# A change to a kernel

A Trainium2 kernel in Tile. Each change is traced through the code before it is run; then its result is given, and at the end why.

## The inputs

From the reference program:

~~~python
D_MODEL = 1024
BATCH = 1
SEQ = 256
DEPTH = 1
CHUNK = 64
A_HEADS = 8
A_LATENT = 128
IDX_HEADS = 8
IDX_DIM = 64
TOPK_KEYS_MAX = 256
A_QBLOCK = 64
REL_BUCKETS = 32
REL_MAX_DIST = 128
SSM_D_INNER = 1024
SSM_HEADDIM = 64
SSM_HEADS = SSM_D_INNER // SSM_HEADDIM
SSM_GROUPS = 4
SSM_STATE = 128
SSM_CONV = 4
SSM_CONV_DIM = SSM_D_INNER + 2 * SSM_GROUPS * SSM_STATE
DT_MIN = 0.001
DT_MAX = 0.1
N_EXPERTS = 32
TOPK_EXPERTS = 4
D_FF_EXPERT = D_MODEL
SWIGLU_LIMIT = 7.0
SWIGLU_ALPHA = 1.702
MOE_BLOCK = 256
DEEPNORM_ALPHA = (2.0 * DEPTH) ** 0.25
DEEPNORM_BETA = (8.0 * DEPTH) ** -0.25
LN_EPS = 1e-5
IN_SPLITS = (A_HEADS * A_LATENT, A_LATENT, IDX_HEADS * IDX_DIM, IDX_DIM, IDX_HEADS,
             SSM_D_INNER, SSM_CONV_DIM, SSM_HEADS, D_MODEL, D_MODEL)
D_IN_PROJ = sum(IN_SPLITS)
kernel_name = "hybrid_dsa_ssd_moe_streaming_block"
~~~

The reference program's inputs, by name, type and shape:

~~~text
x: float32 [1, 256, 1024]
c: float32 [1, 1024]
w_mod: float32 [1, 1024, 6144]
b_mod: float32 [1, 6144]
w_in: float32 [1, 1024, 6872]
kv_norm_w: float32 [1, 128]
idx_k_norm_w: float32 [1, 64]
idx_k_norm_b: float32 [1, 64]
rel_bias: float32 [32, 8]
conv_w: float32 [1, 4, 2048]
conv_b: float32 [1, 2048]
dt_bias: float32 [1, 16]
a_log: float32 [1, 16]
d_skip: float32 [1, 16]
ssm_norm_w: float32 [1, 1024]
w_proj_a: float32 [1, 1024, 1024]
w_proj_b: float32 [1, 1024, 1024]
w_out: float32 [1, 1024, 1024]
ln1_g: float32 [1, 1024]
ln1_b: float32 [1, 1024]
w_router: float32 [1, 1024, 32]
b_router: float32 [1, 32]
w1: float32 [1, 32, 1024, 2048]
b1: float32 [1, 32, 2048]
w2: float32 [1, 32, 1024, 1024]
b2: float32 [1, 32, 1024]
ln2_g: float32 [1, 1024]
ln2_b: float32 [1, 1024]
~~~

## The kernel

This version passes the check below. Parts that the changes do not touch are left out, as marked.

~~~python
import math
from contextlib import ExitStack
import numpy as np
import concourse.bass as bass
import concourse.tile as tile
from concourse import mybir
from concourse._compat import with_exitstack
F32 = mybir.dt.float32
F32R = mybir.dt.float32r
BF = mybir.dt.bfloat16
I32 = mybir.dt.int32
AF = mybir.ActivationFunctionType
OP = mybir.AluOpType
# ... lines 14 to 18 left out
KD = 8
NH = 8
NE = 32
# ... lines 22 to 52 left out
T = 32
M = 64
FULL = 3 * M
# ... lines 56 to 81 left out
def kernel_body(ctx, tc, A, out, dbg=None):
# ... lines 83 to 86 left out
    V = nc.vector
    G = nc.gpsimd
    def dump(name, ap):
        if dbg is not None and (dbg is True or name in dbg):
# ... lines 91 to 102 left out
    ps = fstack.enter_context(tc.tile_pool(name="fps", bufs=1, space=PSUM))
# ... lines 104 to 121 left out
    iota32 = cst[:, 256:384]
    iota64 = cst[:, 384:512]
# ... lines 124 to 146 left out
        V.bn_aggr(out=mv[:, 0:2], in_=st)
        act(mv[:, 2:3], mv[:, 1:2], AF.Sqrt, bias=epst)
        V.reciprocal(out=mv[:, 3:4], in_=mv[:, 2:3])
# ... lines 150 to 152 left out
    def b8(nm, dt=F32):
        return b8f(nm, dt).rearrange("p (k s) -> p k s", k=KD)
# ... lines 155 to 169 left out
    cT = fp.tile([P, KD], F32, name="cT")
# ... lines 171 to 184 left out
    def mod_step_v(part, k):
# ... lines 186 to 194 left out
        if k == KD - 1:
# ... lines 196 to 199 left out
    def mod_step(part, k, w=None):
# ... lines 201 to 203 left out
        for j in range(4):
            mm(mps[part][32 * j:32 * j + 32, :], lhsT=cT[:, k:k + 1].to_broadcast([P, 32]),
               rhs=w[:, 0, j * 512:(j + 1) * 512], start=(k == 0), stop=(k == KD - 1), skip_group_check=True)
    def mod_done(part):
        mrow = bms.pop()
        V.tensor_tensor(mrow, mps[part], mrow, op=OP.add)
# ... lines 210 to 239 left out
        V.tensor_tensor(bm, o, bm, op=OP.add)
# ... lines 241 to 261 left out
    def w_parts():
        return [mgp.tile([P, KD * P], F32R, name=nm, bufs=3) for nm in ("wh", "wl")]
# ... lines 264 to 268 left out
    def half_prod(t, h, parts, ns=(0, 1, 2)):
        wh, wl = parts
        for n, (w, u) in enumerate(((wh, uTh), (wh, uTl), (wl, uTh))):
            if n not in ns:
                continue
            for i in range(4):
                k = 4 * h + i
                for a in range(2):
                    mm(t[:, a * S:(a + 1) * S], lhsT=w[:, i, a * P:(a + 1) * P], rhs=u[:, k, :],
                       start=False, stop=(k == KD - 1 and n == 2), skip_group_check=True)
# ... lines 279 to 323 left out
    wik = b8f("wik")[:, 0:KD * 112].rearrange("p (k n) -> p k n", k=KD)
# ... lines 325 to 354 left out
    def split_w(src, m=P):
        wh, wl = (v[:, 0:KD * m].rearrange("p (k m) -> p k m", k=KD) for v in w_parts())
# ... lines 357 to 359 left out
    def prod(o, src, xh, xl, m=P, parts=None):
        wh, wl = parts or split_w(src, m)
        for k in range(KD):
            for i, (a, b) in enumerate(((wh, xh), (wh, xl), (wl, xh))):
                mm(o, lhsT=a[:, k, :], rhs=b[:, k, :], start=(k == 0 and i == 0), stop=(k == KD - 1 and i == 2),
# ... lines 365 to 432 left out
    V.tensor_scalar(flat(x_t), flat(x_t), ALPHA, None, op0=OP.mult)
# ... lines 434 to 436 left out
    xs = b8("xs")
    bc = b8("bc")
    def conv_block(b, t):
        o = (xs if b < 8 else bc)[:, b % 8, :]
# ... lines 441 to 475 left out
    act(flat(xs), flat(xs), AF.Silu)
# ... lines 477 to 497 left out
    V.reciprocal(out=dtmp[:, 2, :], in_=dtmp[:, 2, :])
# ... lines 499 to 532 left out
    for i, tt in enumerate((0, 1, 1)):
# ... lines 534 to 543 left out
    dump("xs", xs)
    dump("bc", bc)
    xdt = b8f("xdt").rearrange("p (a b) -> p a b", a=2)
    for tt in range(2):
        for hf in range(2):
            t = ptr()
            for i in range(4):
                tr(t[:, i * P:(i + 1) * P], xs[:, hf * 4 + i, tt * P:(tt + 1) * P], ident)
# ... lines 552 to 588 left out
    def kv_chain(tt):
# ... lines 590 to 596 left out
        V.reciprocal(out=st[:, 3:4], in_=st[:, 2:3])
# ... lines 598 to 604 left out
        V.tensor_scalar(wq[:, tt, :], t[:, 64:72], float(np.float32(8.0 ** -0.5)), 0.125, op0=OP.mult, op1=OP.mult)
# ... lines 606 to 623 left out
        (V if pr in F9 else G).tensor_tensor(yv, yv, zt, op=OP.mult)
    cbs, lms = {}, {}
    def ssd_a(b):
# ... lines 627 to 634 left out
        for hh in range(2):
# ... lines 636 to 641 left out
            for i, bias in enumerate((ncs[:, 0, h:h + 1], suf[:, h:h + 1], ncs[:, 1, h:h + 1])):
# ... lines 643 to 645 left out
    def ssd_b(b):
# ... lines 647 to 654 left out
        V.scalar_tensor_tensor(yT[:, b, :], xs[:, b, :], dskip[:, b:b + 1], yps[:, 0:S], op0=OP.mult, op1=OP.add)
    msteps = [(part, k) for part in (1, 2) for k in range(KD)]
    mdone = []
    def m_step():
        if mdone:
            mod_done(mdone.pop())
        if msteps:
# ... lines 662 to 665 left out
            if k == KD - 1:
# ... lines 667 to 753 left out
        V.reciprocal(out=rst, in_=rst)
# ... lines 755 to 766 left out
    def p_gate(cg, pr, mid=None):
        t = pair(slab(cg + pr * 256), mid)
        sg = w512("sg")
        act(sg, t, AF.Sigmoid)
        sgs[cg, pr] = sg
    mob = b8("mob")
    mgTh = mgp.tile([P, UNIT], F32R, name="mgTh", tag="mgT1").rearrange("p (k s) -> p k s", k=KD)
    mgTl = mgp.tile([P, UNIT], F32R, name="mgTl", tag="mgT2").rearrange("p (k s) -> p k s", k=KD)
    def p_merge(cg, pr):
# ... lines 776 to 782 left out
        sg = sgs[cg, pr]
        mo = flat(mob[:, 2 * pr:2 * pr + 2, :])
        if cg == C_GB:
            V.tensor_tensor(mo, sg, t, op=OP.mult)
        else:
            V.tensor_tensor(sg, sg, t, op=OP.mult)
            V.tensor_tensor(mo, mo, sg, op=OP.add)
            split(mo, flat(mgTh[:, 2 * pr:2 * pr + 2, :]), flat(mgTl[:, 2 * pr:2 * pr + 2, :]))
    PTs, lgs = {}, {}
    def att_a(tt, hg):
# ... lines 793 to 805 left out
        V.tensor_reduce(out=sm[:, 0, 0:per], in_=lgv, axis=AX.X, op=OP.max, negate=True)
        for i in range(per):
            act(lgv[:, i, :], lgv[:, i, :], AF.Exp, bias=sm[:, 0, i:i + 1], accum_out=sm[:, 1, i:i + 1])
        V.reciprocal(out=sm[:, 2, 0:per], in_=sm[:, 1, 0:per])
# ... lines 810 to 878 left out
    wt = {}
    nl = [0]
    def load_b2():
        wt["b2"] = ring2()[0:32, 0:D]
        nc.sync.dma_start(wt["b2"], A["b2"][0])
    def load_fin():
        wt["fin"] = ring2()[0:3, 0:D]
        for r, v in enumerate((mod_rows(2, 2)[0:1, :], A["ln2_g"], A["ln2_b"])):
            nc.sync.dma_start(wt["fin"][r:r + 1, :], v)
    def load_unit(i, blk):
        e, j = divmod(i, 12)
        if j < KD:
# ... lines 891 to 894 left out
            wt[i] = t.rearrange("p (g c) -> p g c", g=2)
        elif e < NE - 1:
            q = j - KD
            wt[i] = load_rows(w2[e, q * 256:(q + 1) * 256, :], ring2)
        else:
            nh, kg = divmod(j - KD, 2)
            wt[i] = load_rows(w2[e, kg * 512:(kg + 1) * 512, nh * 512:(nh + 1) * 512], ring2)
    loads = [lambda blk, i=i: load_unit(i, blk) for i in range(12 * NE)]
    loads.insert(12 * (NE - 1), lambda blk: load_fin())
    loads.insert(12 * (NE - 2), lambda blk: load_b2())
    def load_more(n, blk=None):
        for _ in range(n):
            if loads:
                loads.pop(0)(blk)
# ... lines 909 to 911 left out
    wrt = rwt[:, 0:S].rearrange("p (k e) -> p k e", k=KD)
    wrm = lnp.tile([P, KD, NE], F32, name="wrm")
    nc.scalar.dma_start(wrt, A["w_router"][0].rearrange("(k p) e -> p k e", p=P))
    ws = rwt[:, 256:384].rearrange("p (j e) -> p j e", j=4)
    wsb = lnp.tile([P, 4, NE], F32, name="wsb")
    wv4 = rwt[:, 384:416].rearrange("p (j k) -> p j k", j=4)
    sc2 = const.tile([P, KD], F32, name="sc2")
# ... lines 919 to 922 left out
    for i, nm in enumerate(("ln1_g", "ln1_b")):
        nc.scalar.dma_start(gbr[8 * i:8 * i + 8, :], A[nm][0].rearrange("(k c) -> k c", c=P))
    gbT = prmT[:, 88:104].rearrange("p (g k) -> p g k", g=2)
    def router_weights():
# ... lines 927 to 934 left out
        for j in range(4):
            V.tensor_tensor(wrm, wrt, wv4[:, j, :].unsqueeze(2).to_broadcast([P, KD, NE]), op=OP.mult)
            V.tensor_reduce(out=ws[:, j, :], in_=wrm.rearrange("p k e -> p e k"), axis=AX.X, op=OP.add)
        t = pm()
        mm(t[:, 0:4 * NE], lhsT=ones, rhs=flat(ws), start=True, stop=True)
        V.tensor_copy(flat(wsb), t[:, 0:4 * NE])
# ... lines 941 to 968 left out
    load_more(EARLY, last_slab[0])
# ... lines 970 to 972 left out
    ps = rstack.enter_context(tc.tile_pool(name="ops", bufs=1, space=PSUM, reuse_waits="tile"))
    l36 = const.tile([P, 2, 36], F32, name="l36")
    mskb = const.tile([P, 2, NE], BF, name="mskb")
# ... lines 976 to 982 left out
    def out_mm(tt, hf, k, wh, wl, cs=slice(0, 512)):
        ts = slice(tt * P, (tt + 1) * P)
        for i, (x, w) in enumerate(((mgTh, wh), (mgTl, wh), (mgTh, wl))):
            j = mm(po[tt][hf][:, cs], lhsT=x[:, k, ts], rhs=w[:, cs], start=(k == 0 and i == 0),
                   stop=(k == KD - 1 and i == 2), skip_group_check=True)
# ... lines 988 to 996 left out
    xT2 = b8f("x1T").rearrange("p (t k s) -> p t k s", t=2, k=KD)
    lgt = lnp.tile([P, 2, 2, NE], F32, name="lgt")
# ... lines 999 to 1006 left out
    def sv(f, *a, **k):
        return seq("V", f(*a, **k))
    def sa(*a, **k):
        return seq("A", act(*a, **k))
    def spe(f, *a, **k):
        return seq("T", f(*a, **k))
# ... lines 1013 to 1023 left out
    def route_mm(tt, ks):
        for k in ks:
            spe(mm, prt[tt][:, 0:NE], lhsT=xT2[:, tt, k, :], rhs=wrm[:, k, :], start=(k == 0),
                stop=(k == KD - 1), skip_group_check=True)
    def aggr(mv, st):
        sv(V.bn_aggr, out=mv[:, 0:2], in_=st)
        sa(mv[:, 2:3], mv[:, 1:2], AF.Sqrt, bias=epst)
    def stats_rs(mv, nb=True):
        sv(V.reciprocal, out=mv[:, 3:4], in_=mv[:, 2:3])
        sv(V.scalar_tensor_tensor, mv[:, 4:5], mv[:, 0:1], -1.0, mv[:, 3:4], op0=OP.mult, op1=OP.mult)
    def norm_a(tt, c0, c1):
        r = x_t[:, tt, c0:c1]
        sv(V.scalar_tensor_tensor, r, r, mv1[tt][:, 0:1], l1g[:, c0:c1], op0=OP.subtract, op1=OP.mult)
    def norm_b(tt, c0, c1):
        r = x_t[:, tt, c0:c1]
        sv(V.scalar_tensor_tensor, r, r, mv1[tt][:, 3:4], l1b[:, c0:c1], op0=OP.mult, op1=OP.add)
# ... lines 1040 to 1044 left out
    def bn2(tt, i):
        sv(V.bn_stats, out=stb[tt][:, i, :], in_=x_t[:, tt, i * 512:(i + 1) * 512])
    def logit_a(tt):
        sv(V.scalar_tensor_tensor, lgt[:, tt, 0, :], wsb[:, 3, :], mv1[tt][:, 4:5], wsb[:, 2, :], op0=OP.mult, op1=OP.add)
    def logit_b(tt):
        sv(V.scalar_tensor_tensor, lgt[:, tt, 0, :], prt[tt][:, 0:NE], mv1[tt][:, 3:4], lgt[:, tt, 0, :],
           op0=OP.mult, op1=OP.add)
    def logit_c(tt):
        mv = mv2[tt]
        sv(V.tensor_scalar, mv[:, 5:6], mv[:, 0:1], -1.0, None, op0=OP.mult)
        sv(V.scalar_tensor_tensor, lgt[:, tt, 1, :], wsb[:, 1, :], mv[:, 5:6], lgt[:, tt, 0, :], op0=OP.mult, op1=OP.add)
# ... lines 1056 to 1060 left out
    def top4():
        l, m8 = [l36[:, tt, 0:NE] for tt in range(2)], [rm8[:, tt, :] for tt in range(2)]
        rk = [lnp.tile([P, 36], F32, name="rk", bufs=2) for _ in range(2)]
        for tt in range(2):
            sv(V.scalar_tensor_tensor, l[tt], lgt[:, tt, 1, :], mv2[tt][:, 3:4], wsb[:, 0, :], op0=OP.mult, op1=OP.add)
        for tt in range(2):
            sv(V.max, out=m8[tt], in_=l[tt])
        for tt in range(2):
            sv(V.tensor_copy, m8[tt][:, 4:8], l36[:, tt, 32:36])
        for tt in range(2):
            sv(V.match_replace, out=rk[tt], in_to_replace=m8[tt], in_values=l36[:, tt, :], imm_value=GONE)
        for tt in range(2):
            sv(V.tensor_scalar, mskb[:, tt, :], rk[tt][:, 0:NE], -2e38, None, op0=OP.is_lt)
# ... lines 1074 to 1094 left out
    def add_a(tt, c0, c1):
        sv(V.tensor_tensor, lo[:, D + c0:D + c1], po[tt][1][:, c0 - 512:c1 - 512], g1b[:, c0:c1], op=OP.mult)
        sv(V.tensor_tensor, x_t[:, tt, c0:c1], x_t[:, tt, c0:c1], lo[:, D + c0:D + c1], op=OP.add)
    def bn1(tt, c0, c1):
        for c in range(c0 // 256, c1 // 256):
            sv(V.bn_stats, out=st1[:, tt, c, :], in_=x_t[:, tt, c * 256:(c + 1) * 256])
    def last_mm(tt, cs):
        for k in range(KD):
            wh, wl = wos[k // 2]
            j = out_mm(tt, 1, k, wh[:, k % 2, :], wl[:, k % 2, :], cs)
        order["T"] = j.ins.name
    last_mm(0, slice(0, 512))
    t0 = route_turn(0, 0, 4)
    add_a(0, 512, 1024)
    bn1(0, 512, 1024)
    route_copy(0, 0, 4, t0)
    aggr(mv1[0], st1[:, 0])
    last_mm(1, slice(0, 256))
    t0 = route_turn(0, 4, 4)
    route_copy(0, 4, 4, t0)
    norm_a(0, 0, NA)
    stats_rs(mv1[0])
    norm_g(0, NA)
    add_a(1, 512, 768)
    norm_b(0, 0, NA)
    bn1(1, 512, 768)
    bn2(0, 0)
    last_mm(1, slice(256, 512))
    add_a(1, 768, 1024)
    bn1(1, 768, 1024)
    t1 = route_turn(1, 0, 4)
    route_copy(1, 0, 4, t1)
    route_mm(0, range(WARM[1]))
    dummies(WARM[0])
    t1 = route_turn(1, 4, 4)
    route_mm(0, range(WARM[1], 8))
    aggr(mv1[1], st1[:, 1])
    route_copy(1, 4, 4, t1)
    bn2(0, 1)
    norm_a(1, 0, NB)
    aggr(mv2[0], stb[0])
    stats_rs(mv1[1])
    norm_g(1, NB)
    logit_a(0)
    norm_b(1, 0, NB)
    logit_b(0)
    stats_rs(mv2[0])
    bn2(1, 0)
    second_apply(0)
    route_mm(1, range(8))
    dummies(WARM[2])
    logit_a(1)
    logit_c(0)
    logit_b(1)
    bn2(1, 1)
    aggr(mv2[1], stb[1])
    logit_c(1)
    stats_rs(mv2[1])
    second_apply(1)
    top4()
    dump("x1", x_t)
    dump("n2", n2)
    rstack.close()
    mstack.close()
    mp = ctx.enter_context(tc.tile_pool(name="moe", bufs=1, side="right", reuse_waits="tile"))
    ps = ctx.enter_context(tc.tile_pool(name="mps", bufs=1, space=PSUM, reuse_waits="tile"))
    load_more(NR - EARLY)
    acc = [[ps.tile([P, 512], F32, name="acc%d%d" % (tt, hf)) for hf in range(2)] for tt in range(2)]
    X = [ps.tile([P, 512], F32, name="px%d" % i) for i in range(2)]
    Y = [ps.tile([P, 512], F32, name="py%d" % i) for i in range(2)]
    gates = mp.tile([P, 2, NE], F32, name="gates")
    posm = mp.tile([P, 2, NE], F32, name="posm")
    gp = mp.tile([P, 2, NE, 3], BF, name="gp")
    cnt = mp.tile([P, NE + 1], I32, name="cnt")
    trsb = mp.tile([P, P], BF, name="trsb")
    G.tensor_copy(trsb, trs)
    selc = mp.tile([96, NE], BF, name="selc")
    for j in range(3):
        G.tensor_copy(selc[32 * j:32 * j + 32, :], ident[0:32, 0:32])
    t = X[0]
    spe(mm, t[:, 0:32], lhsT=trsb, rhs=mskb[:, 0, :], start=True, stop=True, skip_group_check=True)
    spe(mm, t[:, 32:64], lhsT=trsb, rhs=mskb[:, 1, :], start=True, stop=False, skip_group_check=True)
    spe(mm, t[:, 32:64], lhsT=onesb, rhs=mskb[:, 0, :], start=False, stop=True, skip_group_check=True)
    spe(mm, t[:, 64:96], lhsT=onesb, rhs=mskb[:, 0, :], start=True, stop=False, skip_group_check=True)
    spe(mm, t[:, 64:96], lhsT=onesb, rhs=mskb[:, 1, :], start=False, stop=True, skip_group_check=True)
    for tt in range(2):
        for nh in range(2):
            spe(mm, acc[tt][nh], lhsT=zb, rhs=identb[:, None, :].to_broadcast([P, 4, P]), start=True, stop=False,
                skip_group_check=True)
    pw = Y[1]
    dummies(WARM[4])
# ... lines 1186 to 1191 stand in the diff
    dump("cnt", cnt)
    def buf(nm, shape, dt=F32, bufs=1, tag=None):
        return mp.tile([P] + shape, dt, name=nm, tag=tag or nm, bufs=bufs)
    def wide(nm, dt=F32):
        return buf(nm, [512], dt, 4, "t2k")
    def act_tiles(spare):
        return (wide("go"), wide("so")) if spare else (buf("gu", [512]), buf("sgm", [256]))
    aT = buf("aT", [256])
# ... lines 1200 to 1206 stand in the diff
                V.tensor_scalar(oh[:, tt, :], io, float(base), posm[:, tt, e:e + 1], op0=OP.add, op1=OP.is_equal)
            else:
                V.tensor_scalar(oh[:, tt, :], io, posm[:, tt, e:e + 1], None, op0=OP.is_equal)
    def gather(oh, x, k0, t, m):
        n = 512 // m
        for i in range(n):
            for tt in range(2):
                mm(t[:, i * m:(i + 1) * m], lhsT=n2[:, tt, cut(k0 + i)], rhs=oh[:, tt, :], start=(tt == 0),
                   stop=(tt == 1), skip_group_check=True)
        ks = slice(k0, k0 + n)
        o = x[:, ks, :]
        V.tensor_tensor(o, t.rearrange("p (a s) -> p a s", a=n), sc2[:, ks].unsqueeze(2).to_broadcast([P, n, m]),
                        op=OP.mult)
        G.tensor_tensor(o, o, sh2[:, ks].unsqueeze(2).to_broadcast([P, n, m]), op=OP.add)
    def slots(e, oh, t, nm, bufs):
        sT, gs = buf("sT" + nm, [2, P], F32R, bufs), buf("gs" + nm, [1], F32, bufs)
        tb = t.bitcast(BF)
        for tt in range(2):
            tr(tb[:, tt * P:(tt + 1) * P], oh[:, tt, :], identb)
        for tt in range(2):
            mm(t[:, 256:259], lhsT=oh[:, tt, :], rhs=gp[:, tt, e, :], start=(tt == 0), stop=(tt == 1),
               skip_group_check=True)
        V.tensor_copy(flat(sT), tb[:, 0:256])
        V.tensor_reduce(out=gs, in_=t[:, 256:259], axis=AX.X, op=OP.add)
        return sT, gs
    def swiglu(h, spare=False):
        (gu, sg), w = act_tiles(spare), 256
        gt, ut = gu[:, 0:w], gu[:, w:2 * w]
        V.tensor_scalar(gt, h[:, 0:w], SWIGLU_LIMIT, None, op0=OP.min)
        sg = sg[:, 0:w]
        act(sg, gt, AF.Sigmoid, scale=SWIGLU_ALPHA)
        V.tensor_scalar(ut, h[:, w:2 * w], -SWIGLU_LIMIT, SWIGLU_LIMIT, op0=OP.max, op1=OP.min)
        V.scalar_tensor_tensor(ut, ut, 1.0, gt, op0=OP.add, op1=OP.mult)
        V.tensor_tensor(ut, ut, sg, op=OP.mult)
        return ut
    def first_bias(e, h, m):
        for c in range(4):
            t, j = h[c * m // P], c * m % P
            mm(t[j:j + m, :], lhsT=selc[:, e:e + 1].to_broadcast([96, m]), rhs=b1v[:, :, c * 256:c * 256 + 256],
               start=True, stop=False, skip_group_check=True)
    def first_mm(w, x, h, m, k):
        for c in range(4):
            t, j = h[c * m // P], c * m % P
            mm(t[j:j + m, :], lhsT=x[:, k, 0:m], rhs=w[:, :, c * 256:c * 256 + 256], start=False,
               stop=(k == KD - 1), skip_group_check=True)
    def turn(us, h, a):
        for i, u in enumerate(us):
            for c in range(2):
                tr(h[i][:, cut(c)], u[:, cut(c)], ident)
            act(a[:, i * 256:i * 256 + 256], h[i][:, 0:256], AF.Copy)
    def second_mm(w, y, a, m, k):
        n = P // m
        j = k % n
        c, q = k % 2, k // 2
        b = q // n * 256 + c * P + q % n * m
        mm(y[m * j:m * j + m, :], lhsT=a[:, b:b + m], rhs=w, start=(k < n), stop=(k >= KD - n), skip_group_check=True)
    def w2_part(e, k, nh):
        if e < NE - 1:
            return wt[e * 12 + KD + k // 2][:, k % 2, nh * 512:(nh + 1) * 512]
        return wt[e * 12 + KD + nh * 2 + k // 4][:, k % 4, :]
    def scale_y(y, gs, tag=None):
        v = [wide(nm, F32R) if tag else buf(nm, [512], F32R, 2) for nm in ("yh", "yl")]
        act(v[0], y, AF.Copy, scale=gs)
        V.scalar_tensor_tensor(v[1], y, gs, v[0].bitcast(F32), op0=OP.mult, op1=OP.subtract)
        return v
    def scatter(nh, sT, v):
        for tt in range(2):
            for y in v:
                mm(acc[tt][nh], lhsT=sT[:, tt, :], rhs=y, start=False, stop=False, skip_group_check=True)
    counts, hints = {}, {}
    def load_count(e):
# ... lines 1278 to 1314 stand in the diff
        with tc.If(counts[e] > LOW[p], label="%s%d_%d" % (nm, e, p)):
            if p < 3:
                will(e, nm, p + 1)
# ... lines 1318 to 1326 stand in the diff
            nc.sync.dma_start(dw, w1[e, cut(k), :])
            first_mm(dw.rearrange("p (g c) -> p g c", g=2), xo, h, M, k)
        turn([swiglu(t, True) for t in h], h, a)
        y = X[1], Y[1]
        for q in range(4):
            v = dw.rearrange("p (a n) -> p a n", n=D)
            nc.sync.dma_start(v, w2[e, q * 256:(q + 1) * 256, :].rearrange("(a p) n -> p a n", p=P))
            for k in range(2 * q, 2 * q + 2):
                for nh in range(2):
                    second_mm(v[:, k % 2, nh * 512:(nh + 1) * 512], y[nh], a, M, k)
        for nh in range(2):
            scatter(nh, sg[0], scale_y(y[nh], sg[1], "t2k"))
    def gate_values():
        for tt in range(2):
            m8 = rm8[:, tt, :]
            nm = buf("rnm", [4], bufs=2)
            V.tensor_scalar(nm[:, 0:1], m8[:, 0:1], -1.0, None, op0=OP.mult)
            ex = buf("rex", [NE], bufs=2)
            act(ex, l36[:, tt, 0:NE], AF.Exp, bias=nm[:, 0:1])
            V.tensor_tensor(ex, ex, mskb[:, tt, :], op=OP.mult)
            V.tensor_reduce(out=nm[:, 1:2], in_=ex, axis=AX.X, op=OP.add)
            V.reciprocal(out=nm[:, 2:3], in_=nm[:, 1:2])
            V.tensor_scalar(gates[:, tt, :], ex, nm[:, 2:3], None, op0=OP.mult)
        dump("gates", gates)
        gr = buf("gr", [2, NE])
        V.tensor_copy(gp[:, :, :, 0], gates)
        V.tensor_tensor(gr, gates, gp[:, :, :, 0], op=OP.subtract)
        V.tensor_copy(gp[:, :, :, 1], gr)
        V.tensor_tensor(gr, gr, gp[:, :, :, 1], op=OP.subtract)
        V.tensor_copy(gp[:, :, :, 2], gr)
    st2 = buf("st2", [2, 2, 6])
    def res(tt, hf, eng):
        cs = slice(hf * 512, (hf + 1) * 512)
        tmp = wide("ftmp")
        V.tensor_tensor(tmp, acc[tt][hf], fin[0][:, cs], op=OP.mult)
        eng.tensor_tensor(x_t[:, tt, cs], x_t[:, tt, cs], tmp, op=OP.add)
    def res_stats(tt, hf):
        V.bn_stats(out=st2[:, tt, hf, :], in_=x_t[:, tt, hf * 512:(hf + 1) * 512])
    fin = {}
    def fin_split():
        r, o = wt["fin"], ring2()
        fin[0], fin[1] = o[:, 0:D], o[:, D:2 * D]
        o = ring2()
        fin[2] = o[:, 0:D]
        h = o[:, D:2 * D].bitcast(BF)[0:96, 0:D]
        V.memset(h, 0.0)
        for j in range(3):
            V.tensor_copy(h[32 * j:32 * j + 3, :], r)
            if j < 2:
                V.tensor_tensor(r, r, h[32 * j:32 * j + 3, :], op=OP.subtract)
        fin[3] = h
    def fin_row(i, hf, t):
        cs = slice(hf * 512, (hf + 1) * 512)
        mm(t, lhsT=selc[:, i:i + 1].to_broadcast([96, P]), rhs=fin[3][:, cs], start=True, stop=True,
           skip_group_check=True)
        if hf:
            V.tensor_copy(fin[i][:, cs], t)
        else:
            act(fin[i][:, cs], t, AF.Copy)
    FC = 768, 864
    fmv = [buf("fmv", [6], bufs=2) for _ in range(2)]
    def fin_mv(tt):
        mv = fmv[tt]
        V.bn_aggr(out=mv[:, 0:2], in_=st2[:, tt])
        act(mv[:, 2:3], mv[:, 1:2], AF.Sqrt, bias=epst)
    def fin_a(tt):
        a = x_t[:, tt, 0:FC[tt]]
        V.scalar_tensor_tensor(a, a, fmv[tt][:, 0:1], fin[1][:, 0:FC[tt]], op0=OP.subtract, op1=OP.mult)
    def fin_nb(tt):
        mv = fmv[tt]
        V.reciprocal(out=mv[:, 3:4], in_=mv[:, 2:3])
        V.scalar_tensor_tensor(mv[:, 4:5], mv[:, 0:1], -1.0, mv[:, 3:4], op0=OP.mult, op1=OP.mult)
    def fin_b(tt):
        mv, fc = fmv[tt], FC[tt]
        a, b = x_t[:, tt, 0:fc], x_t[:, tt, fc:]
        act(b, b, AF.Identity, bias=mv[:, 4:5], scale=mv[:, 3:4])
        G.tensor_tensor(b, b, fin[1][:, fc:], op=OP.mult)
        G.tensor_tensor(b, b, fin[2][:, fc:], op=OP.add)
        V.scalar_tensor_tensor(a, a, mv[:, 3:4], fin[2][:, 0:fc], op0=OP.mult, op1=OP.add)
        o = out[0, tt * P:(tt + 1) * P, :]
        (nc.scalar if tt else nc.sync).dma_start(o[:, 0:fc], a)
        nc.sync.dma_start(o[:, fc:], b)
    order_all = ctx.enter_context(tc.manual_schedule())
    xg, hg = {}, {}
    def pair_hots(q):
        hg[q] = buf("hg", [2, 2, M], bufs=2)
        xg[q] = buf("xg", [KD, 2 * M], bufs=2)
        for i in range(2):
            onehot(hg[q][:, :, i, :], 2 * q + i, iota64[:, 0:M], 0)
    def pair_gather(q, half):
        gather(hg[q].rearrange("p t e s -> p t (e s)"), xg[q], 4 * half, Y[0], 2 * M)
    def xs(e):
        o = e % 2 * M
        return xg[e // 2][:, :, o:o + M]
    pair_hots(0)
    pair_gather(0, 0)
    pair_gather(0, 1)
# ... lines 1424 to 1475 stand in the diff
            for tt in range(2):
                t = (X[0], Y[0])[tt]
                tr(t[0:32, 0:P], gates[:, tt, :], ident)
                V.tensor_copy(gTs[:, tt * P:(tt + 1) * P], t[0:32, 0:P])
            for tt in range(2):
                for nh in range(2):
                    mm(acc[tt][nh], lhsT=gTs[:, tt * P:(tt + 1) * P], rhs=b2s[:, nh * 512:(nh + 1) * 512], start=False,
                       stop=False, skip_group_check=True)
            load_more(1)
        if e == NE - 2:
            fin_split()
    e = NE - 1
    for nh in range(2):
# ... lines 1489 to 1496 stand in the diff
                res_stats(tt, 0)
    res(0, 1, V)
    res_stats(0, 1)
    res(1, 1, G)
    fin_mv(0)
    fin_a(0)
    fin_nb(0)
    res_stats(1, 1)
    fin_mv(1)
    fin_b(0)
    fin_a(1)
    fin_nb(1)
    fin_b(1)
_INS = ['x', 'c', 'w_mod', 'b_mod', 'w_in', 'kv_norm_w', 'idx_k_norm_w', 'idx_k_norm_b', 'rel_bias', 'conv_w', 'conv_b',
        'dt_bias', 'a_log', 'd_skip', 'ssm_norm_w', 'w_proj_a', 'w_proj_b', 'w_out', 'ln1_g', 'ln1_b', 'w_router',
        'b_router', 'w1', 'b1', 'w2', 'b2', 'ln2_g', 'ln2_b']
def build(nc, inputs, dbg=None):
    arrays = {}
    aps = {}
    items = [(n, np.ascontiguousarray(np.asarray(inputs[n]))) for n in _INS] + list(shape_constants().items())
    for name, a in items:
        arrays["in_" + name] = a
        aps[name] = nc.dram_tensor("in_" + name, a.shape, mybir.dt.from_np(a.dtype), kind="ExternalInput").ap()
    out = nc.dram_tensor("out", (1, S, D), F32, kind="ExternalOutput").ap()
    with tile.TileContext(nc) as tc:
        kernel_body(tc, aps, out, dbg)
    return arrays
def kernel(**inputs):
    import concourse.bacc as bacc
    from concourse.bass_utils import run_bass_kernel_spmd
    nc = bacc.Bacc("TRN2", target_bir_lowering=False, num_devices=1)
    arrays = build(nc, inputs)
    r = run_bass_kernel_spmd(nc, [arrays], core_ids=[0])
    return r.results[0]["out"]
~~~

## The check

Each version is built for the chip and then run in the instruction-level simulator with its race detector on. The run must end, and the outputs must be finite and agree with the reference within bounds. A version can fail by a data race, a semaphore race, a deadlock, NaN or inf, wrong values, a read of memory that it has not written, or a refusal by the build. The simulator fills memory that was never written with NaN and refuses most reads of bytes that still belong to an earlier tile. Tile gives a tile its slot at its first write; tiles of one tag take their slots in the order in which the code first writes them, while other ready work may be reordered; a deadlock over slots is found when the kernel is built. The race detector takes semaphore waits and drains, with what follows from them, as order. Queue order serves between TensorE's matmuls and transposes, except in the row-tile case below; on another engine it does not order a compute instruction's write after an earlier compute instruction's read, whatever the distance. It also counts as data races, when nothing orders them, two engines on one PSUM bank and 32-partition quadrant, reads included; two matmuls from different row tiles of one tiling mode into one bank and quadrant; and two Pool instructions in which different Q7 cores both read or both write the same 16 partitions, the cores being counted from each operand's start partition. A wait on an engine's compute instruction covers its earlier compute instructions. Most reads of SBUF or PSUM bytes last written under another tensor's name are refused, padding included.

## Change 1, to the kernel above

~~~diff
--- before.py
+++ after.py
@@ -1186,6 +1186,7 @@
     sv(V.scalar_tensor_tensor, flat(posm), t[:, 0:64], 1.0, flat(mskb), op0=OP.add, op1=OP.mult)
     most = mp.tile([P, 1], F32, name="most")
     sv(V.tensor_reduce, out=most, in_=t[:, 64:96], axis=AX.X, op=OP.max)
+    sv(V.scalar_tensor_tensor, most, t[:, 64:65], float(FULL - M), most, op0=OP.add, op1=OP.max)
     sv(V.tensor_copy, cnt[:, 0:NE], t[:, 64:96])
     sv(V.tensor_copy, cnt[:, NE:NE + 1], most)
     dump("posm", posm)
@@ -1200,7 +1201,7 @@
     aTs = {1: buf("aT1", [256]), 2: buf("aT2", [512]), 3: buf("aT3", [512])}
     xo = buf("xo", [KD, M])
     b1v = b1s.rearrange("p (g c) -> p g c", g=2)
-    LOW = {1: T, 2: M, 3: 2 * M}
+    LOW = {1: T, 2: M, 3: 2 * M, 4: FULL}
     def onehot(oh, e, io, base):
         for tt in range(2):
             if base:
@@ -1278,37 +1279,50 @@
         counts[e] = nc.values_load(cnt[0:1, e:e + 1], min_val=0, max_val=256)
         for p in (1, 2, 3):
             hints[e, p] = counts[e] > LOW[p]
-    more = {}
+    more, hots = {}, {}
     def put_hot(e, io, base, nm, bufs=1):
         o = buf("hp" + nm, [2, P], BF, bufs)
         onehot(o, e, io, base)
         return o
-    def own_gather(e, base):
-        g = buf("hgo", [2, M])
-        onehot(g, e, iota64[:, 0:M], base)
+    def own_gather(e, g):
         gather(g, xo, 0, X[1], M)
+    def more_hots(e, p, early=False):
+        if p > 1:
+            g = buf("hgo" if early else "hgx", [2, M])
+            onehot(g, e, iota64[:, 0:M], LOW[p])
+            return g, put_hot(e, iota64, LOW[p], "o" if early else "x")
+        return None, put_hot(e, iota32, T, "f")
+    def more_in(e, p):
+        g, put = hots[e, p]
+        own_gather(e, g)
+        more[e, p] = slots(e, put, Y[1], "2" if p == 4 else str(p), 1)
     def more_first(e, p):
         if p == 1:
-            put = put_hot(e, iota32, T, "o")
+            with tc.If(counts[e] > M):
+                more_in(e, 2)
             x, h, m = xs(e)[:, :, T:M], (Y[0],), T
         else:
-            put = put_hot(e, iota64, LOW[p], "o")
-            own_gather(e, LOW[p])
-            x, h, m = xo, (Y[0], X[1]), M
+            if p == 3:
+                hots[e, 3] = more_hots(e, 3)
+                more_in(e, 3)
+            x, h, m = xo, (X[1], Y[1]), M
         first_bias(e, h, m)
         for k in range(KD):
             first_mm(wt[e * 12 + k], x, h, m, k)
         us = [swiglu(t, True) for t in h]
-        more[e, p] = slots(e, put, Y[1], str(p), 1)
+        if p == 1:
+            more[e, 1] = slots(e, hots[e, 1][1], Y[1], "1", 1)
         turn(us, h, aTs[p])
     def more_second(e, p, nhs):
         m = T if p == 1 else M
-        ys = X[1], Y[1]
+        ys = (X[1], Y[1]) if p == 2 else (X[0], Y[0])
+        v = {}
         for nh in nhs:
             for k in range(KD):
                 second_mm(w2_part(e, k, nh), ys[nh], aTs[p], m, k)
+            v[nh] = scale_y(ys[nh], more[e, p][1], "t2k")
         for nh in nhs:
-            scatter(nh, more[e, p][0], scale_y(ys[nh], more[e, p][1], "t2k"))
+            scatter(nh, more[e, p][0], v[nh])
     def will(e, nm, p=1):
         tc.mark_branch_hint_location("%s%d_%d" % (nm, e, p), hint=hints[e, p], engines=[mybir.EngineType.PE])
     def if_more(e, nm, f, *a, p=1):
@@ -1318,9 +1332,10 @@
             f(e, p, *a)
             if p < 3:
                 if_more(e, nm, f, *a, p=p + 1)
-    def rest(e, dw):
-        own_gather(e, FULL)
-        sg = slots(e, put_hot(e, iota64, FULL, "o"), Y[1], "2", 1)
+    def rest(e, p, dw):
+        hots[e, p] = more_hots(e, p)
+        more_in(e, p)
+        sg = more[e, p]
         h, a = (X[0], Y[0]), aTs[2]
         first_bias(e, h, M)
         for k in range(KD):
@@ -1424,52 +1439,64 @@
     late = []
     for e in range(NE):
         last = e == NE - 1
-        load_count(e)
+        if e:
+            load_count(e)
         q = e // 2 + 1
         if q < NE // 2 and e % 2 == 0:
             pair_hots(q)
-        put = put_hot(e, iota32, 0, "", 2)
-        h, y = X[0], (X[1], Y[1])
-        will(e, "a")
-        first_bias(e, (h,), T)
+        put = put_hot(e, iota32 if e else iota64, 0, "", 2)
+        h, y, m, a = (X[0],), (X[1], Y[1]), T, aT
+        if e:
+            for p in (1, 2):
+                hots[e, p] = more_hots(e, p, True)
+            will(e, "a")
+        else:
+            h, m, a = (X[0], Y[0]), M, aTs[2]
+        first_bias(e, h, m)
         for k in range(KD):
-            first_mm(wt[e * 12 + k], xs(e), (h,), T, k)
+            first_mm(wt[e * 12 + k], xs(e), h, m, k)
             if k == 1 and e == 0:
                 gate_values()
+            if e == 0:
+                load_more(1)
             if k == 1 and last:
                 for v in late:
                     scatter(*v)
                 for i in range(3):
                     for hf in range(2):
                         fin_row(i, hf, (X[1], Y[1])[hf])
-        us = [swiglu(h)]
-        if_more(e, "a", more_first)
-        load_more(KD)
+        us = [swiglu(t, i > 0) for i, t in enumerate(h)]
+        if e:
+            if_more(e, "a", more_first)
+            load_more(KD)
         if not last:
-            will(e, "b")
+            if e:
+                will(e, "b")
             for v in late:
                 scatter(*v)
             if q < NE // 2:
                 pair_gather(q, e % 2)
         sT, gs = slots(e, put, Y[1], "", 2)
-        turn(us, (h,), aT)
+        turn(us, h, a)
         if not last:
             for k in range(KD):
                 for nh in range(2):
-                    second_mm(w2_part(e, k, nh), y[nh], aT, T, k)
+                    second_mm(w2_part(e, k, nh), y[nh], a, m, k)
             late = [(nh, sT, scale_y(y[nh], gs)) for nh in range(2)]
-            if_more(e, "b", more_second, (0, 1))
+            if e:
+                if_more(e, "b", more_second, (0, 1))
             load_more(3 if e == LATE else 4)
         if e == 0:
             V.tensor_scalar(flat(x_t), flat(x_t), ALPHA, None, op0=OP.mult)
         if e == LATE:
             dw = ring2()
-            worst = nc.values_load(cnt[0:1, NE:NE + 1], min_val=0, max_val=256)
+            worst = nc.values_load(cnt[0:1, NE:NE + 1], min_val=0, max_val=512)
             with tc.If(worst > FULL):
                 for i in range(NE):
                     n = nc.values_load(cnt[0:1, i:i + 1], min_val=0, max_val=256)
-                    with tc.If(n > FULL):
-                        rest(i, dw)
+                    for p in (2, 3, 4) if i == 0 else (4,):
+                        with tc.If(n > LOW[p]):
+                            rest(i, p, dw)
         if e == NE - 3:
             gTs = wide("gTs")[0:32, :]
             b2s = wt["b2"]
@@ -1489,8 +1516,9 @@
         for k in range(KD):
             second_mm(w2_part(e, k, nh), y[nh], aT, T, k)
         will(e, "b%d_" % nh)
+        v = scale_y(y[nh], gs)
         if_more(e, "b%d_" % nh, more_second, (nh,))
-        scatter(nh, sT, scale_y(y[nh], gs))
+        scatter(nh, sT, v)
         if nh == 0:
             for tt in range(2):
                 res(tt, 0, G)
~~~

### Trace

1. Hunks in order.
- H1: one VectorE op folds `t[:, 64:65]` + 128 into `most` (`t` = `X[0]`).
- H2: `LOW[4] = FULL` = 192.
- H3: new `hots`, `more_hots`, `more_in`; tags "hgo", "hgx", "hpo", "hpx", "hpf". The p=2 gather and `slots` move into a new `tc.If(counts[e] > M)` inside the p=1 body. For p>1, `h` = (`X[1]`, `Y[1]`). `more_second` uses (`X[0]`, `Y[0]`) for p=1,3 and scales before scattering (tag "t2k").
- H4: `rest(e, p, dw)` goes through `more_hots` and `more_in`.
- H5: expert 0 runs with m=64, `h` = (`X[0]`, `Y[0]`), `aTs[2]`, `load_more(1)` per k, no Ifs. For e>0 the one-hots of p=1,2 are built ahead of the If. `worst` bound 512; overflow of expert 0 goes to `rest` with p=2,3,4.
- H6: in the last expert `scale_y` moves ahead of `if_more`.

2. H1. `most` = max(count0 + 128, max count). `worst > 192` then holds when count0 > 64 or any count > 192. Largest value is 256+128 = 384, inside `max_val=512`. The op has one PSUM tensor input and one SBUF input, `most`, written by the `tensor_reduce` on the line above; both go through `sv`, and Tile tracks the read after write. All neighbours on bank `X[0]` are VectorE. Legal and initialised.

3. Slot coverage. Expert 0: main path slots 0..63, `rest` p=2 64..127, p=3 128..191, p=4 192..255, guarded by `n > LOW[p]`. Experts 1..31: main 0..31, p=1 32..63, p=2 64..127, p=3 128..191, `rest` p=4 192..255. With 256 tokens × 4 / 32 experts the mean count is 32, so the p=1 branch runs for many experts; whether 64 is exceeded depends on the data.

4. Expert 0 shapes. `first_mm` with m=64: c=0,1 go to `h[0]` partitions 0 and 64, c=2,3 to `h[1]`. `xs(0)` is 64 wide, `x[:, k, 0:m]` fits. `turn` writes `a[:, 0:512]`; `aTs[2]` is [512]. `second_mm`: n=2, b = q·256 + c·128 + (q%2)·64 with q//2: k=0 gives 0, k=3 gives 192, k=7 gives 256+128+64 = 448, end 512. Output halves j = k%2 of 64 partitions, matched by `put_hot(e, iota64, 0, ...)`, as in `rest` where `iota64` pairs with M. Is `counts[0]` or `hints[0, p]` read? Every `will` and `if_more` in the loop is under `if e:`; H6 uses e=31; `rest` uses `n`. No missing key.

5. `Y[0]` at e=0. It holds `h[1]`; `pair_gather(1, 0)` overwrites it. Does the gather destroy live data? `swiglu(Y[0], True)` precedes it in the code and leaves its result in SBUF ("t2k", 2 of 4 slots). `turn` afterwards transposes into `Y[0][:, 0:256]` after the gather's VectorE read of `Y[0]`, a write after read on one tile that Tile orders. `us[1]` stays live through `slots`, which takes no "t2k" tile. Nothing is lost.

6. Ring loads at e=0. Count: eight `load_more(1)` replace `load_more(KD)`, so the pop order is unchanged. Each new tile takes the slot that `wt[k]` releases after its four matmuls, provided NR units are resident; the ring definition and NR are left out. The earlier single call needed eight released slots at a later point; one per finished k needs the same slots, each after its last reader is already traced. No cycle appears in the printed lines.

7. Early one-hots, e>0. Per trip: "hp" (bufs 2), "hpf", "hgo", "hpo" (bufs 1 each) are written outside any If. Readers: "hpf" in the p=1 body, "hgo" and "hpo" in `more_in(e, 2)`. Trip e+1 rewrites them after all Ifs of trip e in program order, so each slot's readers are traced before the next write. If a branch is skipped the tile is only written. p=3 and `rest` use "hgx"/"hpx", allocated and read inside one If, so they never wait on the early tags. The cycle that a shared tag "o" would form is closed by `"o" if early else "x"`. At e=31 the same holds.

8. `more[e, 2]` across Ifs. `sT2`/`gs2` and `xo` are written in `If(counts > M)` nested in `If(counts > T)`. Readers: `first_mm(…, xo, …)` in `If(counts > LOW[2])`, and `more_second` under the same condition; `LOW[2]` = M, so writer and readers run together. `gather` with m=64: n=8, one call fills all eight k of `xo`. p=3 rewrites `xo` in the If nested after the p=2 body has been traced. `sT2` is reused by `rest` with "2" for p=2 and 4: at e=LATE this follows `if_more(e, "b", …)`, and each `rest` reads `sg` within its own If. How Tile releases a tile whose writer sits two Ifs deep is left out; sequentially each generation's readers precede the next writer.

9. PSUM in `more_first`. p=1: `more_in(e, 2)` uses `X[1]` and `Y[1]`, evacuated by VectorE inside the inner If; `h` = `Y[0]`; `slots` reuses `Y[1]`. `X[0]` is untouched, although its data is already consumed into `us`. p=2: `first_bias` has `start=True` on both 64-partition halves of `X[1]` and `Y[1]`, clearing the bits over the quadrants written; `first_mm` accumulates on all 512 columns. For p=3, `more_in` finishes with both banks before `first_bias`. Are the K=96 bias matmuls and K=128 matmuls different row tiles? All operands start at partition 0, the same row position.

10. `more_second` banks. p=1 uses `X[0]`, `Y[0]`. `X[0]` was last read by the ScalarE copy in the main `turn`; `Y[0]` by the gather's VectorE op. `pair_gather` of the next trip rewrites every column with `start=(tt == 0)`. With m=32, k=0..3 carry `start` on four separate quadrants. p=2 uses `X[1]`, `Y[1]`; `late` has already been scaled into "yh"/"yl". "t2k" count: `scale_y` twice gives 4 tiles, read by `scatter` after; bufs is 4, an exact fit. Is another "t2k" tile live? `gTs` is allocated after `if_more` at e=29 and read at once; `ftmp` is consumed in `res`; `us[1]` only at e=0. In `more_first` two `swiglu(t, True)` also take 4. The fit holds.

11. H6. nh=0: `second_mm` into `X[1]`, `scale_y` reads it into "yh"/"yl" before p=2 overwrites `X[1]`. Slots, bufs 2: `late` of e=30 holds both, scattered at `k == 1 and last`; nh=0 takes slot 0, nh=1 slot 1. `scatter(nh, sT, v)` follows the If; `v` is local to the loop, distinct from the dict in `more_second`. `acc` stays in separate tiles with `start=False`.

12. Space. New tags: "hpf" 512 B, "hpx" 512 B, "hgx" 2·64·4 = 512 B per partition, 1536 B. The total cannot be formed. One more If per expert and earlier `values_load` use add no visible limit.

13. Weighing. No certain fault was found. Possible ones, in order: a build-time slot deadlock or refusal from tiles crossing nested Ifs or the ring, resting on unseen lines; SBUF space; wrong values in rarely run branches. The riskiest access is `more_second` writing `X[1]` at p=2 in the last expert, closed by `v = scale_y(y[nh], gs)` standing before `if_more`. The forecast is a pass.

Verdict before the run: it passes the check (chance of passing: 77 in 100).

### Result

The version passed the check.

## Why change 1 passed

A near version deadlocked:

~~~text
DeadlockException: Deadlock detected!
Tile hgo_4086 (needed by I-4025, BassTileConditionalBlock from kernel.py::1329) is waiting for a slot of tag 'hgo' (without tag= or offset=, a tile's tag is its name) of pool 'moe' (bufs=1); all of that tag's slots are held by hgo_3888.
If the tiles on a line above must be live at the same time, raise bufs= for their tag or give some of them another tag.
  line 1556, in kernel: arrays = build(nc, inputs)
  line 1549, in build: with tile.TileContext(nc) as tc:
~~~

From that version to this one:

~~~diff
--- before.py
+++ after.py
@@ -1287,9 +1287,9 @@
     def own_gather(e, g):
         gather(g, xo, 0, X[1], M)
-    def more_hots(e, p):
+    def more_hots(e, p, early=False):
         if p > 1:
-            g = buf("hgo", [2, M])
+            g = buf("hgo" if early else "hgx", [2, M])
             onehot(g, e, iota64[:, 0:M], LOW[p])
-            return g, put_hot(e, iota64, LOW[p], "o")
+            return g, put_hot(e, iota64, LOW[p], "o" if early else "x")
         return None, put_hot(e, iota32, T, "f")
     def more_in(e, p):
@@ -1449,5 +1449,5 @@
         if e:
             for p in (1, 2):
-                hots[e, p] = more_hots(e, p)
+                hots[e, p] = more_hots(e, p, True)
             will(e, "a")
         else:
~~~

The weak place is the one-hots for p=2, which this change builds ahead of `if_more(e, "a", more_first)`, outside any If. Those tiles have `bufs=1` and are read in `more_in(e, 2)`, inside the block that also holds the nested p=3 body. That body calls `more_hots(e, 3)` and needs tiles of its own.

In the near version both calls use tag "hgo". The message shows the result: `hgo_4086` is needed by `I-4025`, a `BassTileConditionalBlock`, while `hgo_3888` holds the only slot. Likely `hgo_3888` is the early p=2 tile and `hgo_4086` the p=3 tile; the message does not name them so. The block lies inside the p=1 If and needs the slot, while the holder is written before that If and read inside it, so the slot is not freed before that If ends.

The rule comes from the message: tiles of one tag that must be live together need more `bufs` or another tag. In the original kernel each "hgo" tile was written and read inside one If body, one after another.

Here `"hgo" if early else "hgx"` and `more_hots(e, p, True)` separate the two lifetimes. `"o" if early else "x"` likely prevents the same cycle on "hpo"; that edit alone is not run. The pass does not show whether the branches above count 64 executed.

On a chip. No chip run of this version is shown, and a pass in the simulator leaves that open.

The trace in hindsight. The forecast was right. Step 7 decided it: p=3 and `rest` use "hgx"/"hpx", so they do not wait on the early tags. It quoted the "hpo" split as the closing line, while the message names "hgo"; step 13 named a different riskiest access.

Step 4 miswrites the formula, "b = q·256 + c·128 + (q%2)·64"; the code gives (q//2)·256 + c·128 + (q%2)·64. Its values 0, 192 and 448 are right. Step 10 holds for `Y[0]` only while `q < NE // 2`: trips 30 and 31 run no `pair_gather`, so there the last reader before p=1 of `more_second` is the ScalarE copy in the `turn` of `more_first`. Step 12's "One more If per expert" is wrong for expert 0, which loses both of its `if_more` calls.

Steps 6, 8 and 12 rested on left-out lines. The pass settles the ring, nested-If release and space doubts for the build; values in rarely taken branches stay open.

To carry over. When a tile's write is hoisted out of a `tc.If` while its reader stays inside, check whether any tile allocated inside that block, nested Ifs included, shares its tag; count both as live against `bufs`.
